# A change to a kernel

A Trainium2 kernel in Tile. Each change is traced through the code before it is run; then its result is given, and at the end why.

## The inputs

From the reference program:

~~~python
D_MODEL = 2048
BATCH = 1
SEQ = 256
DEPTH = 1
HEAD_DIM = 128
N_ATTN_HEADS = 8
ATTN_WIDTH = N_ATTN_HEADS * HEAD_DIM
N_CONV_GROUPS = 8
CONV_CH = N_CONV_GROUPS * HEAD_DIM
MIX_WIDTH = ATTN_WIDTH + CONV_CH
IN_COLS = 3 * ATTN_WIDTH + 2 * CONV_CH
CONV_K = 31
MOBA_BLOCK = 256
MOBA_TOPK = 3
Q_CHUNK = 128
D_FF = -(-8 * D_MODEL // (3 * 256)) * 256
N_MOD = 6
RMS_EPS = 1e-6
LN_EPS = 1e-5
NEG_INF = -1e30
CTX_LEN = 256
GRID_W = 64
N_MIXERS = 3
MIXER_NA = 0
MIXER_GMLP = 1
MIXER_CONV = 2
NA_HEADS = 16
HEAD_DIM_2 = D_MODEL // NA_HEADS
WIN_H = 8
WIN_W = 16
QROWS = 2
GM_WIDTH = 2 * D_MODEL
GM_GROUPS = 16
GM_GROUP_DIM = GM_WIDTH // GM_GROUPS
GM_CHUNK = 128
FFN_DIM = 5504
EPS = 1e-6
_drawn_inputs = setup_inputs
def setup_inputs(seed=0):
    out = dict(first_inputs(seed))
    for name, value in second_inputs(seed + 1).items():
        if name != "x":
            out[name + "_2"] = value
    return out
def setup_inputs(seed=0):
    import zlib
    import numpy as np
    out = dict(_drawn_inputs(seed))
    spreads = {}
    factors = {'mix_pre_g': 8.0,
     'mix_post_g': 8.0,
     'conv_b': 5.942,
     'conv_ln_g': 8.0,
     'conv_ln_b': 8.0,
     'ffn_pre_g': 7.252,
     'ffn_post_g': 8.0,
     'norm_mix_g_2': 8.0,
     'b_ada_2': 3.362,
     'na_q_g_2': 8.0,
     'na_k_g_2': 8.0,
     'na_rpb_2': 8.0,
     'ffn_conv_b_2': 42.974,
     'norm_ffn_g_2': 8.0}
    for name, (base, spread) in spreads.items():
        noise = np.random.default_rng([zlib.crc32(name.encode()), seed]).standard_normal(out[name].shape)
        drawn = base * np.exp(spread * noise) if base else spread * noise
        out[name] = __import__('jax').numpy.asarray(drawn.astype(out[name].dtype))
    for name, factor in factors.items():
        out[name] = (out[name] * factor).astype(out[name].dtype)
    return out
~~~

## The kernel

This version passes the check below. Parts that the changes do not touch are left out, as marked.

~~~python
from collections import deque
from contextlib import ExitStack
import concourse.bass as bass
import concourse.tile as tile
from concourse import mybir
from concourse.masks import make_identity
from concourse._compat import with_exitstack
F32 = mybir.dt.float32
F32R = mybir.dt.float32r
AF = mybir.ActivationFunctionType
ALU = mybir.AluOpType
AX = mybir.AxisListType
PSUM = bass.MemoryType.PSUM
P = 128
D = 2048
KD = D // P
T = 256
# ... lines 18 to 24 stand in the diff
        first = (nk + 1) // 2
        self.halves = [(0, first), (first, nk)] if nk > 1 else [(0, 1)]
class Raw:
    def __init__(self, src, fn, ncols=2048):
        self.src, self.fn, self.nk, self.ncols = src, fn, 2048 // ncols, ncols
        self.early = False
class Call:
    def __init__(self, fn):
        self.fn = fn
class Phase(Call):
    def __init__(self, name, fn):
        self.name, self.fn = name, fn
@with_exitstack
def blocks_kernel(ctx: ExitStack, tc: tile.TileContext, A, out):
    nc = tc.nc
    cpool = ctx.enter_context(tc.tile_pool(name="cpool", bufs=1))
    big = ctx.enter_context(tc.tile_pool(name="big", bufs=1))
    wpool = ctx.enter_context(tc.tile_pool(name="wpool", bufs=1))
    sp = ctx.enter_context(tc.tile_pool(name="sp", bufs=1))
    pmain = ctx.enter_context(tc.tile_pool(name="pmain", bufs=2, space=PSUM))
    dram = ctx.enter_context(tc.tile_pool(name="dram", bufs=1, space=bass.MemoryType.DRAM))
    paux = ctx.enter_context(tc.tile_pool(name="paux", bufs=1, space=PSUM))
    ctx.enter_context(tc.manual_schedule())
    uid = [0]
    def nm(s):
        uid[0] += 1
        return f"{s}_{uid[0]}"
    def bigt(tag, dt=F32, shape=(P, KD, T)):
        return big.tile(list(shape), dt, tag=tag, name=nm(tag))
    def st(tag, shape, bufs=1, dt=F32):
        return sp.tile(list(shape), dt, tag=tag, name=nm(tag), bufs=bufs)
    def aux():
        return paux.tile([P, 512], F32, tag="a", name=nm("a"), bufs=3)
# ... lines 58 to 62 left out
    def act(o, i, f=AF.Copy, scale=1.0, bias=None, **kw):
        if f in (AF.Ln, AF.Exp):
            log_exp_table()
        elif f in (AF.Silu, AF.Sigmoid):
            table[0] = f
        if bias is None:
            nc.scalar.activation(o, i, f, scale=scale, **kw)
        else:
            nc.scalar.activation(o, i, f, bias=bias, scale=scale, **kw)
    tt = nc.vector.tensor_tensor
    ts = nc.vector.tensor_scalar
    stt = nc.vector.scalar_tensor_tensor
    def split(hi, lo, src):
        act(hi, src)
        tt(lo, src, hi.bitcast(F32), ALU.subtract)
    ident = cpool.tile([P, P], F32, tag="ident", name="ident")
    make_identity(nc, ident)
    ones = cpool.tile([P, P], F32, tag="ones", name="ones")
# ... lines 81 to 107 left out
    vec = {}
# ... lines 109 to 121 left out
        [("fcw2", rows(A["ffn_conv_w_2"][0, 2]))],
        [("fcb", rows(A["ffn_conv_b_2"][0]))],
    ]
    rows_t = bigt("mhi", shape=(P, 32, P))
# ... lines 126 to 132 stand in the diff
        ps = aux()
        nc.tensor.transpose(ps[:, :n], rows_t[:n, gi, :], ident[:n, :n])
        col = cpool.tile([P, n], F32, tag=f"vcol{gi}", name=f"vcol{gi}")
        nc.vector.tensor_copy(col, ps[:, :n])
        o = 0
        for name, a in groups[gi]:
            vec[name] = col[:, o:o + a.shape[0]]
            o += a.shape[0]
    load_cols(0)
# ... lines 142 to 151 stand in the diff
    raw_slots = [(wpool.tile([P, 2048], F32, tag=f"raw{i}", name=f"raw{i}"), None) for i in range(RAW_BUFS)]
    def release(it):
        raw_slots.append(it.slot)
    def more_slots(tag):
        t = bigt(tag, shape=(P, 2, 2048))
        return [t[:, 0, :], t[:, 1, :]]
    def run_items():
        raws = deque(it for it in items if not isinstance(it, Call))
        phase = None
        for it in items:
            if isinstance(it, Phase):
                phase = it.name
            it.phase = phase
        seq, nh = deque(), 0
        for it in raws:
            it.raw = None
            if isinstance(it, WTile):
                it.h0 = nh
                it.parts = [None] * len(it.halves)
                for h in range(len(it.halves)):
                    seq.append((it, h))
                    nh += 1
# ... lines 174 to 179 stand in the diff
                it = raws[0]
                usable = [x for x in raw_slots if x[1] in (None, it.phase)]
                if not usable:
                    return
                raws.popleft()
# ... lines 185 to 190 left out
        def splits(upto):
            while state["split"] < upto and seq:
# ... lines 193 to 209 left out
                hv = hi[:, :w].rearrange("p (k c) -> p k c", c=it.ncols)
                lv = lo[:, :w].rearrange("p (k c) -> p k c", c=it.ncols)
# ... lines 212 to 217 left out
        for it in items:
# ... lines 219 to 224 left out
            elif isinstance(it, Raw) and it.early:
                if seq and seq[0][0] is it:
                    seq.popleft()
                    if not it.fn(it.raw):
                        release(it)
                    pump()
            elif isinstance(it, Raw):
                assert it.raw is not None
                if not it.fn(it.raw):
                    release(it)
                pump()
# ... lines 236 to 248 stand in the diff
                        budget -= cost
                        f()
    class Unit:
        def __init__(self, done):
            self.ps, self.done, self.banks = None, done, set()
            self.left = 0
        def tile(self):
            if self.ps is None:
                self.ps = pmain.tile([P, 1024], F32, tag="m", name=nm("m"))
            return self.ps
        def mm(self, c0, w, lhsT, rhs, last):
            ps = self.tile()
            b = c0 // 512
            nc.tensor.matmul(ps[:, c0:c0 + w], lhsT, rhs, start=b not in self.banks,
                             stop=last, skip_group_check=True)
            self.banks.add(b)
# ... lines 265 to 268 left out
    def feat_mms(u, hv, lv, ncols, klist, ktot, xs, cbase, part=None):
# ... lines 270 to 273 left out
        for n, (m, (a, kx, pos)) in enumerate(steps):
            last = pos == ktot - 1
            ws = slice(m * P, (m + 1) * P)
            for xh, xl, off in xs:
                c0 = cbase(m) + off
# ... lines 279 to 283 left out
    def feat_unit(groups, korder, xs, done, part=None):
        u = Unit(done)
        ktot = len(korder)
        tiles = []
        nk = min(2048 // groups[0][2], ktot)
        for kb in range(0, ktot, nk):
            ks = korder[kb:kb + nk]
            for ap, c0, ncols, cbase in groups:
                def mm(it, h, ks=ks, kb=kb, ncols=ncols, cbase=cbase):
                    a, b = it.halves[h]
                    hv, lv = it.parts[h]
                    feat_mms(u, hv, lv, ncols,
                             [(i - a, ks[i][1], kb + i) for i in range(a, b)],
                             ktot, xs(), cbase,
                             part if b + kb == ktot else None)
                    if h == len(it.halves) - 1:
                        u.finish()
                r = ks[0][0]
                assert [k[0] for k in ks] == list(range(r, r + len(ks)))
# ... lines 303 to 313 stand in the diff
                for i in range(a, b):
                    k = kb + i
                    for xh, xl, t, col in xs():
# ... lines 317 to 323 stand in the diff
        u.left = len(tiles)
        return tiles
    full = [(k, k) for k in range(KD)]
    def rsqrt(ps, scale, eps, shape, tag, on_act=False):
        n = shape[1]
        s = st(tag + "s", [P, 512])[:, :n]
        r = st(tag + "r", [P, 512])[:, :n]
        act(s, ps, AF.Ln, scale=scale, bias=eps[:, 0:1])
        act(r, s, AF.Exp, scale=-0.5)
# ... lines 333 to 335 left out
        else:
            ts(ps, ps, scale, eps[:, 0:1], ALU.mult, ALU.add)
            tt(s, r, r, ALU.mult)
        stt(s, s, -0.5, ps, ALU.mult, ALU.mult)
        stt(r, s, 1.5, r, ALU.add, ALU.mult)
        return r
    mod1 = cpool.tile([P, 6, KD], F32, tag="mod1", name="mod1")
    mod2 = cpool.tile([P, 6, KD], F32, tag="mod2", name="mod2")
    modc = cpool.tile([P, 2, KD], F32, tag="modc", name="modc")
    def ada_tail(ps, dests):
        sb = st("adasb", [P, 512])
        act(sb, ps)
        def tail():
            pt = aux()
            for b in range(4):
                nc.tensor.transpose(pt[:, b * P:(b + 1) * P], sb[:, b * P:(b + 1) * P], ident)
            v = pt.rearrange("p (b j r) -> p j b r", b=4, j=4)
            for n, dst, bias in dests():
                tt(dst.rearrange("p (j b) -> p j b", j=4), v[:, :, :, n],
                   bias.rearrange("p (j b) -> p j b", j=4), ALU.add)
        bg.insert(0, tail)
    def ada_mms(ps, c, raw, start, stop):
        for j in range(4):
            nc.tensor.matmul(ps[32 * j:32 * j + 32, :], c, raw[:, 512 * j:512 * j + 512],
                             start=start, stop=stop)
    def ada_items(ap, chunk, step):
        res = []
        for k in range(KD):
            it = Raw(ap[k * P:(k + 1) * P, chunk * D:(chunk + 1) * D], None)
            it.fn = lambda raw, k=k, it=it: step(it, raw, k)
# ... lines 366 to 390 stand in the diff
        def step(it, raw, k):
            if k == 0:
                box["ps"] = paux.tile([P, 512], F32, tag="ada", name=nm("ada"), bufs=1)
            ada_mms(box["ps"], cols(k), raw, k == 0, k == KD - 1)
            if k == KD - 1:
# ... lines 396 to 401 stand in the diff
        def f():
            for g in fns:
                g()
# ... lines 405 to 414 stand in the diff
        return vec["b_ada_2"][:, i * KD:(i + 1) * KD]
    def scale_col(name, g, sc):
        t = cpool.tile([P, KD], F32, tag=name, name=name)
        stt(t, sc, 1.0, g, ALU.add, ALU.mult)
        return t
    def prod_col(name, a, b):
        t = cpool.tile([P, KD], F32, tag=name, name=name)
        tt(t, a, b, ALU.mult)
        return t
# ... lines 424 to 449 stand in the diff
    def other_cols():
# ... lines 451 to 461 stand in the diff
            k = k0 + i
            act(hh[:, k, :], src[:, i, :], AF.Identity, scale=a[:, k:k + 1], bias=b[:, k:k + 1])
            ts(tmp[:, i, :], src[:, i, :], a[:, k:k + 1], b[:, k:k + 1], ALU.mult, ALU.add)
        tt(hl[:, k0:k0 + n, :], tmp, hh[:, k0:k0 + n, :].bitcast(F32), ALU.subtract)
# ... lines 466 to 529 stand in the diff
    def conv_tap(n, tap):
        cv, u = box["cv"][:, 0, n, :], box["cv"][:, 1, n, :]
        if tap == 30:
            act(cv, u, AF.Identity, scale=cw(30, n), bias=vec["conv_b"][:, n:n + 1])
        else:
# ... lines 535 to 541 stand in the diff
                nc.tensor.matmul(ps[:, :T], ones, cv[:, i, n, :], start=n == 0, stop=n == 7)
            return ps[:, :T]
        def mean():
            b["mu"] = st("mu", [P, T])
            act(b["mu"], total(0), scale=1.0 / 1024)
        def center(q):
            n = slice(4 * q, 4 * q + 4)
            tt(cv[:, 0, n, :], cv[:, 0, n, :], wide(b["mu"]), ALU.subtract)
            act(cv[:, 1, n, :], cv[:, 0, n, :], AF.Square)
        def var():
            r = rsqrt(total(1), 1.0 / 1024, eps5, [P, T], "h")
            b["r"] = st("mu", [P, T])
            nc.vector.tensor_copy(b["r"], r)
        def finish(q):
            n = slice(2 * q, 2 * q + 2)
            tt(cv[:, 0, n, :], cv[:, 0, n, :], wide(b["r"], 2), ALU.mult)
# ... lines 558 to 588 stand in the diff
                sb = b["s"]
                mx = st("mx", [P, 2], bufs=4)
                b["sm"] = sm = st("sm", [P, 2], bufs=4)
                nc.vector.tensor_reduce(mx[:, 0:1], sb[:, 0:P], AX.X, ALU.max, negate=True)
                nc.vector.tensor_reduce(mx[:, 1:2], sb[:, P:384], AX.X, ALU.max, negate=True)
                act(sb[:, 0:P], sb[:, 0:P], AF.Exp, bias=mx[:, 0:1], accum_out=sm[:, 0:1])
                act(sb[:, P:384], sb[:, P:384], AF.Exp, bias=mx[:, 1:2], accum_out=sm[:, 1:2])
            def n(j=j, b=b):
                sb, sm = b["s"], b["sm"]
                nc.vector.reciprocal(sm, sm)
                ts(sb[:, 0:P], sb[:, 0:P], sm[:, 0:1], None, ALU.mult)
                ts(sb[:, P:384], sb[:, P:384], sm[:, 1:2], None, ALU.mult)
            def t(j=j, b=b):
                ps = aux()
                for i in range(3):
# ... lines 604 to 613 stand in the diff
                                 skip_group_check=True)
                split(mh[:, h, :], ml[:, h, :], ps[:, 0:T])
            heads.append((s, e, n, t, o))
        (s0, e0, n0, t0, o0), (s1, e1, n1, t1, o1) = heads
        return [s0, slot(e0, s1), slot(n0, e1), slot(t0, n1), slot(o0, t1), o1]
    def v1_done(hp):
        def f(ps):
            box["v1"] = qkv[:, 4:6, :]
# ... lines 622 to 641 stand in the diff
            act(box["acc"], src, AF.Square)
            return
        sq = st("k4", [P, 1024], bufs=2)
        act(sq, src, AF.Square)
        acc = box["acc"]
        def add():
            tt(acc, acc, sq, ALU.add)
# ... lines 649 to 654 left out
    def ssq_part(b, src):
        if b == 0:
            flush()
            log_exp_table()
            box["tot"] = aux()
        tot = box["tot"][:, :T]
        sq = st("k4", [P, 1024], bufs=2)[:, :512]
        act(sq, src, AF.Square)
        if b == 0:
            nc.tensor.matmul(tot, ones, box["acc"][:, :T], start=True, stop=False)
        for i in range(2):
# ... lines 666 to 673 stand in the diff
        ps = aux()[:, :T]
        for n in (4, 4, 4, 2, 1, 1):
            gs = slice(k, k + n)
            tt(y[:, gs, :], y[:, gs, :], wide(r, n), ALU.mult)
            tt(box["x"][:, gs, :], box["x"][:, gs, :], y[:, gs, :], ALU.add)
            act(y[:, gs, :], box["x"][:, gs, :], AF.Square)
            for i in range(k, k + n):
                nc.tensor.matmul(ps, ones, y[:, i, :], start=i == 0, stop=i == KD - 1)
            k += n
        return inv_rms(ps)
    def pre_norm(r, hh, hl, a, b):
        y, k = box["y"], 0
        for n in (1, 1, 2, 4, 4, 4):
            gs = slice(k, k + n)
# ... lines 688 to 704 stand in the diff
        return [(box["mh"], box["ml"], 0)]
    def finish_mix():
        while conv_q:
            conv_q.popleft()[1]()
        conv_rate[0] = 0
    def with_gain(y, src, gain, k0, n):
# ... lines 711 to 713 left out
        def f(ps):
            if j == 0:
                box["y"] = bigt("y")
                box["A1"] = prod_col("A1", mod1[:, 2, :], vec["mix_post_g"])
            ssq(j, ps)
            y, a = box["y"], box["A1"]
            bg.append(lambda: with_gain(y, ps, a, 4 * j, 4))
# ... lines 721 to 725 left out
    w_out = A["w_out"][0]
    units = [feat_unit([(w_out, 512 * j, 512, lambda m: m * T)], full, mx,
                       w_out_done(j) if j < 3 else lambda ps: None, w_out_part if j == 3 else None)
             for j in range(4)]
# ... lines 730 to 747 stand in the diff
        box["mh"], box["ml"] = t[:, 0:8, :], t[:, 8:16, :]
    w_gate, w_up, w_down = A["w_gate"][0], A["w_up"][0], A["w_down"][0]
    def up1_done(i, n):
        def f(ps):
            w = n * T
            sg = st("k4", [P, 1024], bufs=2)
            act(sg[:, :w], ps[:, :w], AF.Silu)
            tt(sg[:, :w], sg[:, :w], ps[:, 512:512 + w], ALU.mult)
            mh, ml = box["mh"], box["ml"]
            bg.append(lambda: split(mh[:, i:i + n, :], ml[:, i:i + n, :],
                                    sg[:, :w].rearrange("p (a t) -> p a t", a=n)))
        return f
    def down1_done(j, part):
        def f(ps):
# ... lines 762 to 764 left out
            pv = ps.rearrange("p (a t) -> p a t", a=4)
# ... lines 766 to 776 left out
    def down1_part(ps, b):
        y = box["y"]
        yf = y[:, 12 + 2 * b:14 + 2 * b, :].rearrange("p a t -> p (a t)")
        tt(yf, yf, ps[:, 512 * b:512 * b + 512], ALU.add)
        ssq_part(b, yf)
# ... lines 782 to 791 stand in the diff
        for i in range(0, c1 - c0, 2):
            c = (c0 + i) * P
            work += feat_unit([(w_gate, c, 256, lambda m: m * T),
                               (w_up, c, 256, lambda m: 512 + m * T)], full, hx, up1_done(i, 2))
        if part == 5:
            items += spread(work, side)
            work = []
# ... lines 799 to 808 left out
    def ctx_load(it, raw, i):
        b = {}
        tk = slice(i * P, (i + 1) * P)
# ... lines 812 to 823 left out
        def chunks(q):
            gs = slice(4 * q, 4 * q + 4)
# ... lines 826 to 829 left out
            pv = ps.rearrange("p (a t) -> p a t", a=4)
# ... lines 831 to 833 left out
        def parts(q):
            gs = slice(4 * q, 4 * q + 4)
            split(box["ch"][:, gs, tk], box["cl"][:, gs, tk], b[q])
        rest = ([lambda: chunks(0)]
# ... lines 838 to 845 left out
    extra = []
    for i in range(2):
        it = Raw(A["ctx_2"][0, i * P:(i + 1) * P, :], None)
        it.fn = lambda raw, i=i, it=it: ctx_load(it, raw, i)
# ... lines 850 to 879 left out
    def head_norm(sq, src, gain, dst, order=grid):
        ps = aux()
        nc.tensor.matmul(ps, ones, sq, start=True, stop=True)
# ... lines 883 to 894 left out
        def f(ps):
            flush()
            sq = st("k4", [P, 1024], bufs=2)
            act(sq[:, :512], ps[:, :512], AF.Square)
            bg.append(lambda: head_norm(sq[:, :512], ps[:, :512], gq, qn.rearrange("p a t -> p (a t)"), rev))
            bg.extend(attn2_stages(hp))
        return f
    def attn2_stages(hp):
        b = {}
        out_ = box["o"] if hp < 7 else None
        def s(j, i):
            ps = aux()
            nc.tensor.matmul(ps, qn[:, j, i * P:(i + 1) * P], kn[:, j, :], start=True, stop=True)
            b[j, i] = sb = st("s1", [P, 512], bufs=3)
            e0 = 2 - 2 * i
            tt(sb[:, :T].rearrange("p (e c) -> p e c", e=4), ps[:, :T].rearrange("p (e c) -> p e c", e=4),
               box["bias"][:, j, e0:e0 + 4, :], ALU.add)
            act(sb[:, T:], ps[:, T:])
            if i == 1 and j == 1 and hp < 7:
                load_bias(hp + 1)
        def e(j, i):
            sb = b[j, i]
# ... lines 917 to 930 left out
        def o(j):
            ps = aux()
            for c in range(4):
                nc.tensor.matmul(ps[:, :T], vn[:, c, j * P:(j + 1) * P], b["pt"][:, c, :],
                                 start=c == 0, stop=c == 3)
            h = 2 * hp + j
            if hp < 7:
                act(rev(out_[:, h, :]), grid(ps[:, :T]))
            else:
                split(rev(box["mh"][:, h, :]), rev(box["ml"][:, h, :]), grid(ps[:, :T]))
        blocks = [(0, 0), (0, 1), (1, 0), (1, 1)]
        res = []
# ... lines 943 to 957 left out
    def first_k_unit(c0):
        u = Unit(k2_done)
        tiles = []
        def mm(it, h):
            me = tiles.index(it)
            hv, lv = it.parts[h]
            def go(it, h, xs):
                a, b = it.halves[h]
                hv, lv = it.parts[h]
                k0 = 8 * tiles.index(it)
# ... lines 968 to 979 left out
        for kb in (0, 8):
            tiles.append(WTile(wsrc(w_qkv, kb, 8, c0, 256), 8, 256, mm))
        return list(tiles)
    def start_o():
        box["mh"], box["ml"] = bigt("hhi", F32R), bigt("hlo", F32R)
        for g in range(3):
            gs = slice(4 * g, 4 * g + 4)
            split(box["mh"][:, gs, :], box["ml"][:, gs, :], box["o"][:, gs, :])
# ... lines 988 to 994 stand in the diff
            k_tiles = first_k_unit(2048)
        else:
            k_tiles = feat_unit([(w_qkv, 2048 + c, 256, lambda m: m * 512)], full, lat_ctx, k2_done)
        v_tiles = tok_unit(w_qkv, 4096 + c, 256, lat_ctx_tok, v2_done)
        v_tiles[0].pops = (2, 1)
        q_tiles = feat_unit([(w_qkv, c, 256, lambda m: m * T)], full, hx, q2_done(hp))
# ... lines 1001 to 1016 left out
        def f(ps):
            for m in range(4):
                k = 4 * j + m
                stt(box["x"][:, k, :], ps[:, m * T:(m + 1) * T], mod2[:, 2, k:k + 1], box["x"][:, k, :], ALU.mult, ALU.add)
            ssq(j, box["x"][:, 4 * j:4 * j + 4, :].rearrange("p a t -> p (a t)"))
# ... lines 1022 to 1044 left out
    FC = 43
    def up2_done(c, i, n):
        def f(ps):
            z = st("k4", [P, 1024], bufs=2).rearrange("p (a t) -> p a t", a=4)
            for g in range(2):
                for m in range(n):
                    ch = g * FC + c + m
# ... lines 1052 to 1056 left out
            mh, ml = box["mh"], box["ml"]
# ... lines 1058 to 1073 left out
        def f(ps):
            for m in range(4):
                k = 4 * j + m
                stt(box["x"][:, k, :], ps[:, m * T:(m + 1) * T], mod2[:, 5, k:k + 1], box["x"][:, k, :], ALU.mult, ALU.add)
            if part == 5:
                bg.append(lambda: store_out(4 * j, 4))
# ... lines 1080 to 1085 left out
    for part, (c0, c1) in enumerate([(0, 8), (8, 16), (16, 24), (24, 32), (32, 38), (38, 43)]):
        items.append(Call(lambda: alloc_hidden("hhi")))
        work = []
# ... lines 1089 to 1122 left out
~~~

## The check

Each version is built for the chip and then run in the instruction-level simulator with its race detector on. The run must end, and the outputs must be finite and agree with the reference within bounds. A version can fail by a data race, a semaphore race, a deadlock, NaN or inf, wrong values, a read of memory that it has not written, or a refusal by the build. The simulator fills memory that was never written with NaN and refuses most reads of bytes that still belong to an earlier tile. Tile gives a tile its slot at its first write; tiles of one tag take their slots in the order in which the code first writes them, while other ready work may be reordered; a deadlock over slots is found when the kernel is built.

## Change 1, to the kernel above

~~~diff
--- before.py
+++ after.py
@@ -18,7 +18,17 @@
 SCALE = 128 ** -0.5
 NEG = -1e30
 RAW_BUFS = 4
+CONV_RATE = 5
+MIX_ADA = 18
+LATE_ADA = (0, 0)
+START_ADA = 4
+ADA_WAIT = 4
+HEAD_K = 4
+ENTRY_CHUNKS = (4, 4, 4, 4)
+ENTRY = [(sum(ENTRY_CHUNKS[:i]), n) for i, n in enumerate(ENTRY_CHUNKS)]
+HEAD_ADA = 9
 HALF_BUFS = 4
+ENTRY_AHEAD = 3
 class WTile:
     def __init__(self, src, nk, ncols, mm):
         self.src, self.nk, self.ncols, self.mm, self.pops = src, nk, ncols, mm, (1, 1)
@@ -126,7 +136,7 @@
     for gi, g in enumerate(groups):
         o = 0
         for _, a in g:
-            nc.scalar.dma_start(out=rows_t[o:o + a.shape[0], gi, :], in_=a)
+            (nc.gpsimd if gi else nc.sync).dma_start(out=rows_t[o:o + a.shape[0], gi, :], in_=a)
             o += a.shape[0]
     def load_cols(gi):
         n = sum(a.shape[0] for _, a in groups[gi])
@@ -142,10 +152,12 @@
     cact = cpool.tile([P, 3, KD], F32, tag="cact", name="cact")
     act(cact[:, 0, :], vec["c"], AF.Silu)
     qkv = sp.tile([P, 10, T], F32, tag="qkv", name="qkv")
-    cpair = qkv[:, 6:8, :].rearrange("p a (k i r) -> p (a k) i r", i=2, r=16)
+    sel = cpool.tile([P, 1], F32, tag="sel", name="sel")
+    nc.vector.tensor_reduce(sel, ident[:, 0:P:32], AX.X, ALU.add)
     items = []
     bg = deque()
     conv_q = deque()
+    timers = deque()
     conv_rate = [0]
     def wsrc(ap, k0, nk, c0, ncols):
         return ap[k0 * P:(k0 + nk) * P, c0:c0 + ncols].rearrange("(k p) c -> p k c", p=P)
@@ -174,6 +186,7 @@
             elif it.early:
                 seq.append((it, None))
         free = [False] * nh
+        ahead = {"entry": ENTRY_AHEAD}
         state = {"split": 0}
         def pump():
             while raws:
@@ -236,13 +249,17 @@
             else:
                 for h in range(len(it.halves)):
                     n = it.h0 + h
-                    splits(n + HALF_BUFS)
+                    splits(n + ahead.get(it.phase, HALF_BUFS))
                     done = it.mm(it, h)
                     for j in ([n] if done is None else done):
                         free[j] = True
                     for _ in range(it.pops[h]):
                         if bg:
                             bg.popleft()()
+                    for t in timers:
+                        t[0] -= 1
+                    while timers and timers[0][0] <= 0:
+                        timers.popleft()[1]()
                     budget = conv_rate[0]
                     while conv_q and budget > 0:
                         cost, f = conv_q.popleft()
@@ -303,11 +320,11 @@
                 tiles.append(WTile(wsrc(ap, r, len(ks), c0, ncols), len(ks), ncols, mm))
         u.left = len(tiles)
         return tiles
-    def tok_unit(ap, c0, ncols, xs, done):
+    def tok_unit(ap, c0, ncols, xs, done, k0=0, k1=KD):
         u = Unit(done)
         nk = 2048 // ncols
         tiles = []
-        for kb in range(0, KD, nk):
+        for kb in range(k0, k1, nk):
             def mm(it, h, kb=kb):
                 a, b = it.halves[h]
                 hv, lv = it.parts[h]
@@ -317,7 +334,7 @@
                         tk = slice(t * P, (t + 1) * P)
                         u.mm(col, ncols, xh[:, k, tk], hv[:, i - a, :], False)
                         u.mm(col, ncols, xh[:, k, tk], lv[:, i - a, :], False)
-                        u.mm(col, ncols, xl[:, k, tk], hv[:, i - a, :], k == KD - 1)
+                        u.mm(col, ncols, xl[:, k, tk], hv[:, i - a, :], k == k1 - 1)
                 if h == len(it.halves) - 1:
                     u.finish()
             tiles.append(WTile(wsrc(ap, kb, nk, c0, ncols), nk, ncols, mm))
@@ -366,25 +383,31 @@
             it.early = True
             res.append(it)
         return res
-    def ada_vec(ap, chunk, col, dests):
+    def ada_vec(ap, chunk, dests, other=None):
         box = {}
         def step(it, raw, k):
-            c = col(k)[:, 0:1]
             if k == 0:
-                box["it"], box["acc"] = it, raw
-                ts(raw, raw, c, None, ALU.mult)
-                return True
-            acc = box["acc"]
-            for h in range(2):
-                hs = slice(1024 * h, 1024 * h + 1024)
-                stt(acc[:, hs], raw[:, hs], c, acc[:, hs], ALU.mult, ALU.add)
+                while timers:
+                    timers.popleft()[1]()
+                box["it"], box["accs"] = it, [raw] + ([other()] if other else [])
+            for n in range(len(dests) - 1, -1, -1):
+                c, acc = dests[n][0](k), box["accs"][n]
+                if k == 0:
+                    ts(acc, raw, c, None, ALU.mult)
+                    continue
+                for h in range(2):
+                    hs = slice(1024 * h, 1024 * h + 1024)
+                    stt(acc[:, hs], raw[:, hs], c, acc[:, hs], ALU.mult, ALU.add)
             if k == KD - 1:
-                def total():
+                def total(n):
                     ps = paux.tile([P, 512], F32, tag="ada", name=nm("ada"), bufs=1)
-                    ada_mms(ps, ones[:, 0:32], acc, True, True)
-                    ada_tail(ps, dests)
-                    release(box["it"])
-                bg.append(total)
+                    ada_mms(ps, ones[:, 0:32], box["accs"][n], True, True)
+                    ada_tail(ps, lambda: [(0, dests[n][1], dests[n][2]())])
+                    if n == 0:
+                        release(box["it"])
+                for n in range(len(dests)):
+                    timers.append([ADA_WAIT + n, lambda n=n: total(n)])
+            return k == 0
         return ada_items(ap, chunk, step)
     def ada_job(ap, chunk, cols, dests):
         box = {}
@@ -396,6 +419,8 @@
                 ada_tail(box["ps"], dests)
         return ada_items(ap, chunk, step)
     def flush():
+        while timers:
+            timers.popleft()[1]()
         while bg:
             bg.popleft()()
     def slot(*fns):
@@ -405,10 +430,8 @@
         return f
     def col1(k):
         return cact[:, 0, k:k + 1].to_broadcast([P, 32])
-    def col2(k):
-        return cact[:, 1, k:k + 1].to_broadcast([P, 32])
-    def col2c(k):
-        return cpair[:, k].rearrange("p a b -> p (a b)")
+    def col(i):
+        return lambda k: cact[:, i, k:k + 1]
     def b1(i):
         return vec["ada_b"][:, i * KD:(i + 1) * KD]
     def b2(i):
@@ -424,26 +447,41 @@
     cols = {}
     ada1 = A["ada_w"][0]
     xT = bigt("x")
-    xs_tok = bigt("y", shape=(P, 2, D))
     xsT = bigt("mlo")
     box = {"x": xT}
+    def wide(r, n=4):
+        return r.unsqueeze(1).to_broadcast([P, n, T])
     def load_x(raw, i):
         sc = pmain.tile([P, 1024], F32, tag="m", name=nm("m"))
+        tk = slice(i * P, (i + 1) * P)
         ss = st("ss", [P, 2], bufs=2)
         for j in range(2):
             act(sc, raw[:, 1024 * j:1024 * j + 1024], AF.Square, accum_out=ss[:, j:j + 1])
+        for q in range(2):
+            ps = pmain.tile([P, 8, P], F32, tag="m", name=nm("m"))
+            for j in range(8):
+                c = q * 8 + j
+                nc.tensor.transpose(ps[:, j, :], raw[:, c * P:(c + 1) * P], ident)
+            o = xT[:, q * 8:q * 8 + 8, tk]
+            if q == 0:
+                nc.vector.tensor_copy(o, ps)
+            else:
+                act(o, ps)
         s1 = st("ss1", [P, 1], bufs=2)
         tt(s1, ss[:, 0:1], ss[:, 1:2], ALU.add)
         r = rsqrt(s1, 1.0 / D, eps6, [P, 1], "h")
-        ts(xs_tok[:, i, :], raw, r, None, ALU.mult)
-        tk = slice(i * P, (i + 1) * P)
-        for src, dst in ((raw, xT), (xs_tok[:, i, :], xsT)):
-            for q in range(2):
-                ps = pmain.tile([P, 8, P], F32, tag="m", name=nm("m"))
-                for j in range(8):
-                    c = q * 8 + j
-                    nc.tensor.transpose(ps[:, j, :], src[:, c * P:(c + 1) * P], ident)
-                act(dst[:, q * 8:q * 8 + 8, tk], ps)
+        diag = box["diag"][:, tk]
+        ts(diag, ident, r, None, ALU.mult)
+    def scale_x():
+        ps = aux()[:, :T]
+        nc.tensor.matmul(ps, ones, box["diag"][:, :T], start=True, stop=True)
+        r = st("mu", [P, T])
+        act(r, ps)
+        for q in range(4):
+            gs = slice(4 * q, 4 * q + 4)
+            tt(xsT[:, gs, :], xT[:, gs, :], wide(r), ALU.mult)
+    box["diag"] = st("pt", [P, 1024])
+    items.append(Phase("start", lambda: more_slots("y") + [qkv[:, 0:8, :].rearrange("p a t -> p (a t)")]))
     for i in range(2):
         items.append(Raw(A["x"][0, i * P:(i + 1) * P, :], lambda raw, i=i: load_x(raw, i)))
     gq = cpool.tile([P, 1], F32, tag="gq", name="gq")
@@ -451,11 +489,9 @@
         for gi in range(1, len(groups)):
             load_cols(gi)
         ts(gq, vec["na_q_g"], SCALE, None, ALU.mult)
+    def second_cols():
         act(cact[:, 1, :], vec["c_2"], AF.Silu)
         act(cact[:, 2, :], vec["c_ctx_2"], AF.Silu)
-        for i in range(2):
-            nc.vector.tensor_copy(cpair[:, :, i, :], cact[:, 1 + i, :].unsqueeze(2).to_broadcast([P, KD, 16]))
-    items.append(Call(other_cols))
     def modulated(src, hh, hl, a, b, k0, n):
         tmp = st("k4", [P, 1024], bufs=2)[:, :n * T].rearrange("p (a t) -> p a t", a=n)
         for i in range(n):
@@ -466,64 +502,105 @@
     def hx():
         return [(box["hh"], box["hl"], 0)]
     w_in = A["w_in"][0]
-    NA = 6
     def start_entry():
         box["hh"], box["hl"] = bigt("hhi", F32R), bigt("hlo", F32R)
         box["a1"] = cpool.tile([P, KD], F32, tag="a1", name="a1")
-        pm = [pmain.tile([P, 1024], F32, tag="m", name=nm("m")) for _ in range(2)]
-        box["ag"] = [pm[i // 2][:, 512 * (i % 2):512 * (i % 2) + 512] for i in range(4)] + [aux(), aux()]
-        box["tr"] = aux()
-        box["ada"] = paux.tile([P, 512], F32, tag="ada", name=nm("ada"), bufs=1)
-    def entry_ada(raw, i, k):
-        for kc in range(KD):
+    def start_acc():
+        other_cols()
+        box["mh"] = bigt("mhi", F32R)
+        box["cv"] = bigt("y", shape=(P, 2, 8, T))
+        m = box["mh"].bitcast(F32)
+        box["q1"], box["k1"] = m[:, 4:8, :], m[:, 8:12, :]
+        box["v1"] = m[:, 12:16, :].rearrange("p (a b) t -> p a (b t)", a=2)
+    def entry_ada(raw, g, i, t):
+        k0, n = ENTRY[g]
+        kt = KD // n
+        if t == 0:
+            box["ada", i] = aux()
+        ps = box["ada", i][:, :n * P]
+        for kc in range(kt * t, kt * t + kt):
             j = kc % 4
-            nc.tensor.matmul(box["ada"][32 * j:32 * j + 32, i * P:(i + 1) * P], col1(kc), raw[:, kc, :],
-                             start=kc < 4 and i == 0, stop=kc >= 12, skip_group_check=True)
-        if i == 1:
-            box["sb"] = st("adasb", [P, 512])
-            act(box["sb"][:, :T], box["ada"][:, :T])
-        if i == 0 and k > 0:
-            entry_h(k - 1)
-    def entry_h(k):
-        tr = box["tr"]
-        for i in range(2):
-            nc.tensor.transpose(tr[:, i * P:(i + 1) * P], box["sb"][:, i * P:(i + 1) * P], ident)
-        m2 = st("m2", [P, 2], bufs=2)
-        nc.vector.tensor_reduce(m2, tr[:, :T].rearrange("p (i j r) -> p i j r", i=2, j=4)[:, :, :, 0],
-                                AX.X, ALU.add)
-        tt(mod1[:, 0:2, k], m2, vec["ada_b"][:, 0:2 * KD].rearrange("p (i k) -> p i k", i=2)[:, :, k], ALU.add)
-        stt(box["a1"][:, k:k + 1], mod1[:, 1, k:k + 1], 1.0, vec["mix_pre_g"][:, k:k + 1], ALU.add, ALU.mult)
-        modulated(xsT[:, k:k + 1, :], box["hh"], box["hl"], box["a1"], mod1[:, 0, :], k, 1)
-    def entry_mm(it, h, k):
-        hv, lv = it.parts[h]
-        hh, hl = box["hh"][:, k, :], box["hl"][:, k, :]
-        for p in range(NA):
-            o = box["ag"][p][:, h * T:(h + 1) * T]
-            ws = slice(p * P, (p + 1) * P)
-            for n, (l, r) in enumerate(((hv, hh), (hv, hl), (lv, hh))):
-                nc.tensor.matmul(o, l[:, 0, ws], r, start=k == 0 and h == 0 and n == 0,
-                                 stop=k == KD - 1 and n == 2, skip_group_check=True)
-        if k == KD - 1 and h == 1:
-            box["cv"] = bigt("y", shape=(P, 2, 8, T))
-            conv_rate[0] = 4
-            for p in range(NA):
-                glu(p, box["ag"][p])
-            for g in range(0, NA, 2):
-                conv(range(g, g + 2))
-    def entry_w(k):
-        src = w_in[k * P:(k + 1) * P, 3072:5120].rearrange("p (x c) -> p x c", x=2)[:, :, 0:NA * P]
-        return WTile(src, 2, NA * P, lambda it, h: entry_mm(it, h, k))
-    items.append(Phase("entry", lambda: more_slots("y")))
+            nc.tensor.matmul(ps[32 * j:32 * j + 32, :], col1(kc), raw[:, kc - kt * t, :],
+                             start=kc < 4, stop=kc >= 12, skip_group_check=True)
+        if t == n - 1:
+            box["sb", i] = sb = st("hs" if i else "adasb", [P, 512])
+            act(sb[:, :n * P], ps)
+            if i == 0:
+                bg.append(lambda: entry_h(g))
+    def entry_h(g):
+        k0, n = ENTRY[g]
+        tr = paux.tile([P, 512], F32, tag="ada", name=nm("ada"), bufs=1)[:, :2 * n].rearrange("p (i k) -> p i k", i=2)
+        for i in (1, 0):
+            for k in range(n):
+                nc.tensor.matmul(tr[:, i, k:k + 1], box["sb", i][:, k * P:(k + 1) * P], sel, start=True, stop=True)
+        ks = slice(k0, k0 + n)
+        a = box["a1"]
+        tt(mod1[:, 0:2, ks], tr, vec["ada_b"][:, 0:2 * KD].rearrange("p (i k) -> p i k", i=2)[:, :, ks], ALU.add)
+        stt(a[:, ks], mod1[:, 1, ks], 1.0, vec["mix_pre_g"][:, ks], ALU.add, ALU.mult)
+        for k in range(n):
+            modulated(xsT[:, k0 + k:k0 + k + 1, :], box["hh"], box["hl"], a, mod1[:, 0, :], k0 + k, 1)
+    def acc_done(first, last, dst, then=None, scale=1.0):
+        def f(ps):
+            d = dst()
+            pv = ps.rearrange("p (a b) -> p a b", a=d.shape[1])
+            if first:
+                act(d, pv, scale=scale)
+            elif scale == 1.0:
+                tt(d, d, pv, ALU.add)
+            else:
+                stt(d, pv, scale, d, ALU.mult, ALU.add)
+            if last and then:
+                then()
+        return f
+    def entry_unit(c0, k0, k1, dst, **kw):
+        return feat_unit([(w_in, c0, 512, lambda m: m * T)], [(k, k) for k in range(k0, k1)], hx,
+                         acc_done(k0 == 0, k1 == KD, dst, **kw))
+    def conv_units(k0, k1):
+        res = []
+        for h in range(2):
+            hs = slice(4 * h, 4 * h + 4)
+            res += entry_unit(3072 + 512 * h, k0, k1, lambda hs=hs: box["cv"][:, 1, hs, :])
+            res += entry_unit(4096 + 512 * h, k0, k1, lambda hs=hs: box["cv"][:, 0, hs, :],
+                              then=lambda h=h: glu(h))
+        return res
+    def head_units(k0, k1):
+        res = entry_unit(1024, k0, k1, lambda: box["k1"])
+        res += entry_unit(0, k0, k1, lambda: box["q1"], scale=SCALE)
+        res += tok_unit(w_in, 2048, 512, lambda: [(box["hh"], box["hl"], t, 512 * t) for t in range(2)],
+                        acc_done(k0 == 0, k1 == KD, lambda: box["v1"],
+                                 then=lambda: bg.extend(attn1_stages(0) + attn1_stages(1))), k0, k1)
+        return res
+    def spread(work, extra, first=0):
+        res, n = list(work[:first]), 0
+        rest = work[first:]
+        for i, w in enumerate(rest):
+            res.append(w)
+            while n < len(extra) * (i + 1) // len(rest):
+                res.append(extra[n])
+                n += 1
+        return res
+    side = []
+    for ch in (2, 4, 3):
+        side += ada_job(ada1, ch, col1, lambda ch=ch: [(0, mod1[:, ch, :], b1(ch))])
     items.append(Call(start_entry))
-    for k in range(KD + 1):
-        if k < KD:
-            for i in range(2):
-                items.append(Raw(wsrc(ada1, 0, KD, i * D + k * P, P),
-                                 lambda raw, i=i, k=k: entry_ada(raw, i, k), P))
-        else:
-            items.append(Call(lambda: entry_h(KD - 1)))
-        if k > 0:
-            items.append(entry_w(k - 1))
+    adas = [[Raw(wsrc(ada1, t * (KD // n), KD // n, i * D + k0 * P, n * P),
+                 lambda raw, g=g, i=i, t=t: entry_ada(raw, g, i, t), n * P)
+             for i in (1, 0) for t in range(n)] for g, (k0, n) in enumerate(ENTRY)]
+    items += adas[0][:START_ADA] + [Call(scale_x)] + adas[0][START_ADA:]
+    items.append(Phase("entry", lambda: [qkv[:, 0:8, :].rearrange("p a t -> p (a t)")]))
+    items += [Call(flush), Call(start_acc)]
+    for g, (k0, n) in enumerate(ENTRY):
+        w = conv_units(k0, k0 + n)
+        if k0 < HEAD_K:
+            w += head_units(k0, k0 + n)
+        nxt = adas[g + 1] if g + 1 < len(ENTRY) else []
+        for i, t in enumerate(w):
+            m = -(-len(nxt) // (len(w) - i))
+            items += nxt[:m]
+            nxt = nxt[m:]
+            items.append(t)
+        if k0 + n == KD:
+            items += spread(head_units(HEAD_K, KD), side[:HEAD_ADA])
     def cw(tap, n):
         t, o = ("conv_w0", tap) if tap < 16 else ("conv_w1", tap - 16)
         return vec[t][:, o * 8 + n:o * 8 + n + 1]
@@ -535,7 +612,7 @@
             d = 30 - tap
             stt(cv[:, d:], u[:, :T - d], cw(tap, n), cv[:, d:], ALU.mult, ALU.add)
     def ln_stages():
-        cv, mh, ml, b = box["cv"], box["mh"], box["ml"], {}
+        cv, b = box["cv"], {}
         def total(i):
             ps = aux()
             for n in range(8):
@@ -558,31 +635,34 @@
             for i in (2 * q, 2 * q + 1):
                 act(cv[:, 1, i, :], cv[:, 0, i, :], AF.Silu, scale=vec["conv_ln_g"][:, i:i + 1],
                     bias=vec["conv_ln_b"][:, i:i + 1])
-            split(mh[:, 8 + 2 * q:10 + 2 * q, :], ml[:, 8 + 2 * q:10 + 2 * q, :], cv[:, 1, n, :])
+            m = slice(8 + 2 * q, 10 + 2 * q)
+            split(box["mh"][:, m, :], box["ml"][:, m, :], cv[:, 1, n, :])
         return [mean, lambda: center(0), lambda: center(1), var] + [lambda q=q: finish(q) for q in range(4)]
-    def glu(n, ps):
-        sg = st("k4", [P, 1024], bufs=2)[:, :T]
-        act(sg, ps[:, T:2 * T], AF.Sigmoid)
-        tt(box["cv"][:, 1, n, :], ps[:, :T], sg, ALU.mult)
+    def glu(h):
+        n = slice(4 * h, 4 * h + 4)
+        cv = box["cv"]
+        def start_conv():
+            conv_rate[0] = CONV_RATE
+            conv(range(4 * h, 4 * h + 4))
+            if h == 1:
+                conv_q.extend((4, f) for f in ln_stages())
+        bg.append(lambda: act(cv[:, 0, n, :], cv[:, 0, n, :], AF.Sigmoid))
+        bg.append(lambda: tt(cv[:, 1, n, :], cv[:, 1, n, :], cv[:, 0, n, :], ALU.mult))
+        bg.append(start_conv)
     def conv(chunks):
         for tap in [30] + list(range(30)):
             for n in chunks:
                 conv_q.append((1, lambda n=n, tap=tap: conv_tap(n, tap)))
-    def ag_done(ps):
-        for i in range(2):
-            glu(NA + i, ps[:, 512 * i:512 * i + 512])
-        conv(range(NA, 8))
-        conv_q.extend((4, f) for f in ln_stages())
     def attn1_stages(hp):
         q, k, v = box["q1"], box["k1"], box["v1"]
-        mh, ml = box["mh"], box["ml"]
         heads = []
         for j in range(2):
             b = {}
-            def s(j=j, b=b):
+            i = 2 * hp + j if hp < 2 else j
+            def s(i=i, b=b):
                 ps = aux()
-                nc.tensor.matmul(ps[:, 0:P], q[:, j, 0:P], k[:, j, 0:P], start=True, stop=True)
-                nc.tensor.matmul(ps[:, P:3 * P], q[:, j, P:T], k[:, j, :], start=True, stop=True)
+                nc.tensor.matmul(ps[:, 0:P], q[:, i, 0:P], k[:, i, 0:P], start=True, stop=True)
+                nc.tensor.matmul(ps[:, P:3 * P], q[:, i, P:T], k[:, i, :], start=True, stop=True)
                 b["s"] = sb = st("s1", [P, 512], bufs=3)[:, :384]
                 tt(sb, ps[:, :384], cmask.rearrange("p a b -> p (a b)"), ALU.add)
             def e(j=j, b=b):
@@ -604,10 +684,11 @@
                     nc.tensor.transpose(ps[:, i * P:(i + 1) * P], b["s"][:, i * P:(i + 1) * P], ident)
                 b["pt"] = pt = st("pt", [P, 1024])
                 act(pt[:, :384], ps[:, :384])
-            def o(j=j, b=b):
+            def o(j=j, i=i, b=b):
                 ps = aux()
+                mh, ml = box["mh"], box["ml"]
                 h = 2 * hp + j
-                vs = slice(j * P, (j + 1) * P)
+                vs = slice(i * P, (i + 1) * P)
                 nc.tensor.matmul(ps[:, 0:T], v[:, 0, vs], b["pt"][:, 0:T], start=True, stop=False,
                                  skip_group_check=True)
                 nc.tensor.matmul(ps[:, P:T], v[:, 1, vs], b["pt"][:, T:T + P], start=False, stop=True,
@@ -622,20 +703,14 @@
             act(box["v1"], ps[:, :512].rearrange("p (a t) -> p a t", a=2))
             bg.extend(attn1_stages(hp))
         return f
-    def qk1_done(ps):
-        flush()
-        box["q1"], box["k1"] = qkv[:, 0:2, :], qkv[:, 2:4, :]
-        act(box["q1"], ps[:, :512].rearrange("p (a t) -> p a t", a=2), scale=SCALE)
-        act(box["k1"], ps[:, 512:].rearrange("p (a t) -> p a t", a=2))
-    def spread(work, extra, first=0):
-        res, n = list(work[:first]), 0
-        rest = work[first:]
-        for i, w in enumerate(rest):
-            res.append(w)
-            while n < len(extra) * (i + 1) // len(rest):
-                res.append(extra[n])
-                n += 1
-        return res
+    def qk1_done(hp):
+        def f(ps):
+            if hp == 3:
+                flush()
+            box["q1"], box["k1"] = qkv[:, 0:2, :], qkv[:, 2:4, :]
+            act(box["q1"], ps[:, :512].rearrange("p (a t) -> p a t", a=2), scale=SCALE)
+            act(box["k1"], ps[:, 512:].rearrange("p (a t) -> p a t", a=2))
+        return f
     def ssq(j, src):
         if j == 0:
             box["acc"] = st("acc4", [P, 1024])
@@ -666,8 +741,6 @@
             nc.tensor.matmul(tot, ones, sq[:, i * T:(i + 1) * T], start=False, stop=b == 1 and i == 1)
     def inv_rms(ps):
         return rsqrt(ps, 1.0 / D, eps6, [P, T], "h")
-    def wide(r, n=4):
-        return r.unsqueeze(1).to_broadcast([P, n, T])
     def post_norm():
         r = inv_rms(box["tot"][:, :T])
         y, k = box["y"], 0
@@ -688,17 +761,15 @@
             tt(y[:, gs, :], box["x"][:, gs, :], wide(r, n), ALU.mult)
             modulated(y[:, gs, :], hh, hl, a, b, k, n)
             k += n
+    def alloc_mix():
+        box["ml"] = bigt("mlo", F32R)
     work = []
-    work += feat_unit([(w_in, 3072 + NA * P, 256, lambda m: 512 * m),
-                       (w_in, 4096 + NA * P, 256, lambda m: 512 * m + T)], full, hx, ag_done)
-    def alloc_mix():
-        box["mh"], box["ml"] = bigt("mhi", F32R), bigt("mlo", F32R)
     items.append(Phase("mix", lambda: []))
     items.append(Call(alloc_mix))
-    for hp in range(4):
+    for hp in range(2, 4):
         c = 256 * hp
         work += feat_unit([(w_in, c, 256, lambda m: m * T),
-                           (w_in, 1024 + c, 256, lambda m: 512 + m * T)], full, hx, qk1_done)
+                           (w_in, 1024 + c, 256, lambda m: 512 + m * T)], full, hx, qk1_done(hp))
         work += tok_unit(w_in, 2048 + c, 256,
                          lambda: [(box["hh"], box["hl"], t, t * T) for t in range(2)], v1_done(hp))
     def mx():
@@ -730,18 +801,23 @@
     u0, u1 = units[0], units[1]
     u0[0].pops = u1[0].pops = (2, 2)
     work += [u0[0], u1[0], Call(flush), u0[1], u1[1], Call(finish_mix)] + u0[2:] + u1[2:] + units[2] + units[3]
-    side = []
-    side += ada_job(ada1, 2, col1, lambda: [(0, mod1[:, 2, :], b1(2))])
-    side += ada_job(ada1, 4, col1, lambda: [(0, mod1[:, 4, :], b1(4))])
-    side += ada_job(ada1, 3, col1, lambda: [(0, mod1[:, 3, :], b1(3))])
-    items += spread(work, side)
-    def to_ffn1():
-        r = post_norm()
+    n = HEAD_ADA + MIX_ADA
+    items += spread(work[:12], side[HEAD_ADA:n])
+    items.append(Phase("w_out", lambda: more_slots("hhi") + more_slots("hlo")))
+    items += spread(work[12:], side[n:len(side) - sum(LATE_ADA)])
+    def ffn1_post():
+        box["r"] = post_norm()
+        flush()
+    def ffn1_pre():
         flush()
         a = scale_col("a2", vec["ffn_pre_g"], mod1[:, 4, :])
         box["hh"], box["hl"] = bigt("hhi", F32R), bigt("hlo", F32R)
-        pre_norm(r, box["hh"], box["hl"], a, mod1[:, 3, :])
-    items.append(Call(to_ffn1))
+        pre_norm(box["r"], box["hh"], box["hl"], a, mod1[:, 3, :])
+    late = side[len(side) - sum(LATE_ADA):]
+    for it in late:
+        it.early = False
+    items += late[:LATE_ADA[0]] + [Call(ffn1_post)] + late[LATE_ADA[0]:] + [Call(ffn1_pre)]
+    items.append(Call(second_cols))
     items.append(Phase("ffn1", lambda: more_slots("mlo")))
     def alloc_hidden(tag):
         t = bigt(tag, F32R)
@@ -782,10 +858,12 @@
         if b == 1:
             with_gain(y, y[:, 12:16, :].rearrange("p a t -> p (a t)"), box["A2"], 12, 4)
     ada2 = A["w_ada_2"][0]
-    side = ada_vec(ada1, 5, col1, lambda: [(0, mod1[:, 5, :], b1(5))])
+    acc_ctx = lambda: qkv[:, 0:8, :].rearrange("p a t -> p (a t)")
+    side = ada_vec(ada1, 5, [(col(0), mod1[:, 5, :], lambda: b1(5))])
     for ch in (0, 1):
-        side += ada_job(ada2, ch, col2c, lambda ch=ch: [(0, mod2[:, ch, :], b2(ch)), (16, modc[:, ch, :], b2(ch))])
-    side += ada_vec(ada2, 5, col2, lambda: [(0, mod2[:, 5, :], b2(5))])
+        side += ada_vec(ada2, ch, [(col(1), mod2[:, ch, :], lambda ch=ch: b2(ch)),
+                                   (col(2), modc[:, ch, :], lambda ch=ch: b2(ch))], acc_ctx)
+    side += ada_vec(ada2, 5, [(col(1), mod2[:, 5, :], lambda: b2(5))])
     work = []
     for part, (c0, c1) in enumerate([(0, 6), (6, 12), (12, 20), (20, 28), (28, 36), (36, 44)]):
         work.append(Call(lambda: alloc_hidden("mhi")))
@@ -988,7 +1066,7 @@
         bg.append(lambda: split(box["mh"][:, 12:14, :], box["ml"][:, 12:14, :], box["o"][:, 12:14, :]))
     side = deque()
     for ch in (2, 4, 3):
-        side.extend(ada_vec(ada2, ch, col2, lambda ch=ch: [(0, mod2[:, ch, :], b2(ch))]))
+        side.extend(ada_vec(ada2, ch, [(col(1), mod2[:, ch, :], lambda ch=ch: b2(ch))]))
     for hp in range(8):
         c = 256 * hp
         if hp == 0:
~~~

### Trace

1. Hunks in order.
 - Constants: `ENTRY` = (0,4),(4,4),(8,4),(12,4); `ADA_WAIT = 4`.
 - Row DMAs move from the scalar queue to sync/gpsimd.
 - `cpair` goes, `sel` [128,1] comes; new deque `timers`.
 - `ahead` gives 3 halves of lookahead in phase "entry"; timers tick once per half, after the `bg` pops.
 - `tok_unit` takes `k0, k1`.
 - `ada_vec` keeps up to two accumulators (raw slot and `qkv[:, 0:8, :]`) and finishes through `timers`; it uses tags "ada" (PSUM, 1 buffer) and "adasb" (SBUF, 1 buffer).
 - `flush` drains timers before `bg`.
 - Entry is rebuilt: `scale_x`, `entry_ada`, `entry_h`, accumulating units in "y" and "mhi", a `qkv` raw slot.
 - `glu`, `ln_stages`, `attn1_stages`, `qk1_done` are adapted; mix keeps hp 2 and 3; ffn1 entry is split in two; the ffn1 side list uses two-destination `ada_vec`.

2. `sel`: is it the right reduction? `ident[:, 0:P:32]` has ones at partitions 0, 32, 64, 96, so `sel` is 1 there. In `entry_h`, `lhsT = sb[:, k*P:(k+1)*P]` and `rhs = sel` give a sum of one row from each quadrant, which is the four partial sums j = 0..3. Each matmul starts and stops alone in its column; the PSUM page says `first_mm` clears bits and not data, so neighbouring columns keep their values. Closed.

3. `entry_ada`: n = 4, kt = 4, raw viewed as 4 x 512. For t = 0, kc 0..3 each start their own 32-partition quadrant; t = 1 and 2 accumulate; t = 3 has kc 12..15 with stop. The index `kc - kt * t` is 0..3. `ps` is 512 fp32, one bank. Fits.

4. Does `entry_h(0)` read columns before they are loaded? `Call(flush)` precedes `start_acc`, which now calls `other_cols`. `vec["ada_b"]` and `vec["mix_pre_g"]` must therefore come from group 0. The groups are left out; 16 rows of c, 96 of ada_b and 16 of mix_pre_g would be exactly 128. The printed lines do not decide it, so nothing rests on it.

5. Is hh written before use in group g+1? Group 0 has 7 work tiles (4 conv, 2 q/k, 1 token), and `adas[1]` has 8 items: 2 before the first tile and 1 before each of the others. The last `entry_ada` queues `entry_h(1)`, and the last tile's first half pops it. Groups 1 and 2 have 4 tiles with 2 items each, with the same ending. The write is emitted before the next group's matmuls. Sound.

6. "mhi": `other_cols` reads `rows_t` before `box["mh"] = bigt("mhi", F32R)`. q1, k1 and v1 use chunks 4..15; attention for hp 0 and 1 writes mh chunks 0..3, and the rest follow later. `bigt("y")` follows the "start" raws, some of which live on the phase-start slots. The `qkv` slot is listed for "start" and "entry" in turn, on one tile, so accesses are ordered by dependencies. No fault here.

7. `ada_vec` with two destinations. At k = 15: `timers.append([ADA_WAIT + n, ...])` gives counts 4 and 5. `total(n)` calls `ada_tail`, which does `sb = st("adasb", [P, 512])`, `act(sb, ps)` and `bg.insert(0, tail)`. "adasb" has one buffer. Can `total(1)` write a new "adasb" while tail 0, which reads the old one, is still unemitted in `bg`? In the normal pace, `total(0)` fires at the end of a half, the next half pops tail 0 from the front of `bg`, then `total(1)` fires. That order is safe. But the next vector's step contains `if k == 0: while timers: timers.popleft()[1]()`, and steps run inside `splits`, before that half's `bg` pops.

8. Distance in halves between k = 15 of one vector and k = 0 of the next, in ffn1. Side has 16 x 4 = 64 items. Work given to `spread` at part 5: 6 alloc Calls; up units 22 x 4 tiles = 88; down tiles for parts 0..4, whose lines are left out, but a 512-column unit with 6 or 8 k-rows makes 2 tiles, and 4 output blocks make 8 per part, 40 in all. W is 134 on that reading. Item s is placed after work ceil((s+1)·134/64). Index 31: after 67; index 32: after 70. Index 47: after 101; index 48: after 103.

9. With up before down in each part, work 68 is the part-3 alloc Call, so 69 and 70 are tiles: 4 halves. Works 102 and 103 are part-4 up tiles: again 4 halves. Each half call advances the split by one, so k = 15 and the next k = 0 are 4 half calls apart, whatever the lookahead.

10. By hand: call a runs k = 15, timers 4 and 5; end of a: 3, 4; a+1: 2, 3; a+2: 1, 2; a+3: 0, 1, so `total(0)` fires, after the pops of that half, and tail 0 sits at `bg[0]`. Call a+4 begins with `splits`, k = 0 of the next vector runs, and its drain fires `total(1)` before any pop. `bg` is now tail 1, tail 0.

11. What follows on the machine? `act(sb1)` needs the single "adasb" slot, released only after tail 0's transposes of sb0. Tail 1 is emitted first: its transposes read sb1, so they wait for `act(sb1)`. Tail 0 comes after it. Could reordering let tail 0 go first? Both tails make `pt = aux()`, one tag, and tiles of one tag are first written in code order, so pt of tail 1 precedes pt of tail 0. The cycle closes: act(sb1) → tail 0 → tail 1 → act(sb1). The old code appended a single total per vector to `bg`, so two were never outstanding back to back.

12. Would another W save it? A gap of three full tiles (6 halves) fires `total(1)` at the end of a+4 after tail 0 is popped, which is safe; 4 halves or fewer is not. `flush` with both timers pending makes the same inversion. W near 134 gives short gaps, and two vectors are exposed. Hidden Calls in the down lines could shift this.

13. Remaining places. `acc_ctx` overlays `qkv[:, 0:8, :]` after mix is done, and the k = 0 drain emits its read first. `second_cols` precedes every `col(1)` and `col(2)` use. The NA side vectors have a single destination, so no pair arises there.

14. Weighing: data paths, masks and indices of the rebuilt entry hold up. The fault is the pair of totals sharing one "adasb" buffer when the next vector's k = 0 drains timers. It rests on the reconstructed tile count, but under that count it is certain on every schedule and would be seen as a slot cycle at the build. The forecast is a deadlock.

Verdict before the run: it deadlocks (chance of passing: 34 in 100).

### Result

The version deadlocked.

~~~text
DeadlockException: Deadlock detected!
Tile adasb_728_8383 (needed by I-8384, InstActivation from kernel.py::79) is waiting for a slot of tag 'adasb' of pool 'sp' (bufs=1); all of that tag's slots are held by adasb_726_8375.
If the tiles on a line above must be live at the same time, raise bufs= for their tag or give some of them another tag.
  line 1197, in kernel: with tile.TileContext(nc) as tc:
~~~

## Trying a fix

Steps 10 to 12 found this. `adasb_726` is held for tail 0 while `adasb_728` waits at `act(sb, ps)`; only number 727, the second total's "ada" tile, lies between, so tail 0 had made no `aux()` tile. `ada_tail` must emit a queued predecessor first, which covers both drains.

~~~diff
--- before.py
+++ after.py
@@ -360,5 +360,10 @@
     mod2 = cpool.tile([P, 6, KD], F32, tag="mod2", name="mod2")
     modc = cpool.tile([P, 2, KD], F32, tag="modc", name="modc")
+    tails = []
     def ada_tail(ps, dests):
+        for t in tails:
+            if t in bg:
+                bg.remove(t)
+                t()
         sb = st("adasb", [P, 512])
         act(sb, ps)
@@ -371,4 +376,5 @@
                 tt(dst.rearrange("p (j b) -> p j b", j=4), v[:, :, :, n],
                    bias.rearrange("p (j b) -> p j b", j=4), ALU.add)
+        tails[:] = [tail]
         bg.insert(0, tail)
     def ada_mms(ps, c, raw, start, stop):
~~~

Every new "adasb" write now follows the transposes of the previous one in code order, in the k = 0 drain and in `flush` alike, so the cycle is gone. No memory is added; the early tail takes one of three `aux()` slots between complete stages. The remaining risk is a second fault behind the build error, such as the `qkv` accumulator or another slot tag later on, but the data paths look sound. Chance of passing: 73 in 100.

The patched version was refused by the build.

~~~text
DOES NOT COMPILE: [INTERNAL_ERROR] [NCC_INLA001] Unhandled exception with message: === BIR verification failed ===
Reason: Instruction output is consumed by FP32r matmult I-3363 but is not rounded to FP32r
Instruction: I-683
Opcode: Activation
Instruction Source: (Activation: I-683)Source Kernel "kernel:"File "kernel.py",line 79
Output index: 0
Argument AP:
Access Pattern: [[4096,128],[1,1024]]
Offset: 2048
Memory Location: {mhi_42_344}@SB<0,24864>(128x16384)#Internal DebugInfo: <mhi_42_344||[128, 16, 256]>
[cut]
~~~

### A second try, on top of the first

The first fault is gone; its cause was right, and the run shows another one that the deadlock hid. The message, cut at its end, says that Activation I-683 writes `mhi_42_344` at offset 2048, 1024 elements wide, unrounded, while FP32r matmult I-3363 reads that tensor. With 256 elements a chunk this is chunks 8 to 11: `box["k1"]`, written by `act(d, pv, scale=scale)` through `m = box["mh"].bitcast(F32)` in `start_acc`. The in-place adds and `finish` write those chunks later, yet the refusal stands, so the check likely goes by tensor. `q1` and `v1` share the slip. A repair needs a separate F32 tile of tag "mhi", with `mh` made after attention 0 and 1. Their four outputs can wait in `qkv[:, 6:10, :]`, which no printed line uses in mix.

~~~diff
--- before.py
+++ after.py
@@ -514,9 +514,11 @@
     def start_acc():
         other_cols()
-        box["mh"] = bigt("mhi", F32R)
         box["cv"] = bigt("y", shape=(P, 2, 8, T))
-        m = box["mh"].bitcast(F32)
+        m = bigt("mhi")
         box["q1"], box["k1"] = m[:, 4:8, :], m[:, 8:12, :]
         box["v1"] = m[:, 12:16, :].rearrange("p (a b) t -> p a (b t)", a=2)
+    def start_mh():
+        box["mh"] = bigt("mhi", F32R)
+        split(box["mh"][:, 0:4, :], box["ml"][:, 0:4, :], qkv[:, 6:10, :])
     def entry_ada(raw, g, i, t):
         k0, n = ENTRY[g]
@@ -575,5 +577,5 @@
         res += tok_unit(w_in, 2048, 512, lambda: [(box["hh"], box["hl"], t, 512 * t) for t in range(2)],
                         acc_done(k0 == 0, k1 == KD, lambda: box["v1"],
-                                 then=lambda: bg.extend(attn1_stages(0) + attn1_stages(1))), k0, k1)
+                                 then=lambda: bg.extend(attn1_stages(0) + attn1_stages(1) + [start_mh])), k0, k1)
         return res
     def spread(work, extra, first=0):
@@ -693,5 +695,4 @@
             def o(j=j, i=i, b=b):
                 ps = aux()
-                mh, ml = box["mh"], box["ml"]
                 h = 2 * hp + j
                 vs = slice(i * P, (i + 1) * P)
@@ -700,5 +701,8 @@
                 nc.tensor.matmul(ps[:, P:T], v[:, 1, vs], b["pt"][:, T:T + P], start=False, stop=True,
                                  skip_group_check=True)
-                split(mh[:, h, :], ml[:, h, :], ps[:, 0:T])
+                if hp < 2:
+                    act(qkv[:, 6 + h, :], ps[:, 0:T])
+                else:
+                    split(box["mh"][:, h, :], box["ml"][:, h, :], ps[:, 0:T])
             heads.append((s, e, n, t, o))
         (s0, e0, n0, t0, o0), (s1, e1, n1, t1, o1) = heads
~~~

No F32R tile is now written through an F32 view, and no memory is added. `start_mh` follows the last reads of the old "mhi" tile and precedes the stages of hp 2 in `bg`. The convolution has 248 taps at five per half, so `finish` should come well after it. The risks are a left-out user of `qkv` chunks 8 and 9, the one extra `bg` item, and a third hidden fault. Chance of passing: 77 in 100.

The patched version passed the check.

The run confirms that both build errors are gone; the patched version was not run on a chip. The first try cures the slot cycle. The second meets the verifier's rule with a separate F32 tile; by the printed order the chunks were already overwritten with rounded values before `w_out` read them, so for that refusal it mainly quiets the check. It gives up the direct `split` of four attention outputs, now copied through `qkv`. "Every new "adasb" write" overstates: `sb = st("hs" if i else "adasb", [P, 512])` in `entry_ada` is unguarded. "No F32R tile" reaches over left-out lines. The check's reading by tensor was a guess.

## Why change 1 failed

Two rules decide. A one-buffer tag frees its slot only after all accessors, so the queued reader must be able to run before the next first write. Here tail 1, which needs the new tile, came before tail 0 in code order. The slot rule comes from Tile and the first message. Before the change, each vector had one total, whose tail went to the front of `bg`.

The second rule comes from the build's second refusal: as the message puts it, an instruction output consumed by an FP32r matmult has to be rounded to FP32r, and here that fell on an Activation's write to the tensor that the matmult reads. The new `start_acc` kept unrounded `q1`, `k1` and `v1` in the tensor that `w_out` later reads as F32R. By the printed order `finish` overwrites chunks 8 to 15 with rounded values before that read, so this refusal fell on the shared tensor and not on a wrong value shown by any run. Before the change, `qk1_done` and `v1_done` kept them in `qkv`, an F32 tile, and `mh` got its chunks from `split` alone.

On a chip. The build stops while the instructions are being ordered, so no program exists and nothing reaches a chip.

The trace in hindsight. The forecast of a deadlock was right. Steps 7, 10 and 11 found its slot cycle. Step 6 wrote "No fault here" of "mhi", and step 14 accepted the data paths; the second run refused that tile's F32 view, so there the trace missed a fault.

Recounted: 64 side items; 6 + 88 + 40 = 134; items 31, 32, 47, 48 after 67, 70, 101, 103; four halves between in both cases; timers 4 and 5 fall to 0 and 1 at the end of a+3.

The 40 down tiles in step 8 rest on left-out lines, as does the make-up of group 0 in step 4. The first message does not say whether the k = 0 drain or a `flush` fired the second total, so step 12's doubt about the gap stays open.

To carry over. When one producer is changed to emit two results through a one-buffer tag whose reader is deferred to a queue, check every path that drains the producers (a timer, a forced drain, a flush) for a second write of the tag emitted before the first reader, and note that inserting at the queue's front reverses the readers. When a tile is reused under another dtype, check every writer of that tensor against what its matmuls require, and where a writer cannot meet it, give that use a tile of its own.
